# A change to a kernel

A Trainium2 kernel in raw Bass. Each change is traced through the code before it is run; then its result is given, and at the end why.

## The inputs

From the reference program:

~~~python
D_MODEL = 1024
BATCH = 1
SEQ = 256
DEPTH = 2
N_MIXERS = 4
D_FF = 2816
NORM_EPS = 1e-6
GN_EPS = 1e-5
ROPE_THETA = 10000.0
Q_BLOCK = 128
NEG_INF = -1e30
A_HEADS = 16
A_HEAD_DIM = 64
A_PATTERNS = ((128, 1), (512, 4), (2048, 16))
A_GROUPS = len(A_PATTERNS)
A_WIDTH = A_GROUPS * A_HEADS * A_HEAD_DIM
B_HEADS = 16
B_NOPE = 64
B_ROPE = 32
B_QK = B_NOPE + B_ROPE
B_VDIM = 64
B_Q_RANK = 384
B_KV_RANK = 256
C_HEADS = 8
C_KDIM = 128
C_VDIM = 256
C_CHUNK = 128
D_WIDTH = 1024
D_BLOCKS = 4
D_BLOCK = D_WIDTH // D_BLOCKS
D_CONV = 4
LRU_C = 8.0
f32 = jnp.float32
CTX_LEN = 256
GRID_W = 64
MLP_HIDDEN = 4 * D_MODEL
N_MOD = 6
NEG_INF_2 = -1e30
ATTN_HEADS = 16
ATTN_KV_HEADS = 4
ATTN_GROUP = ATTN_HEADS // ATTN_KV_HEADS
HEAD_DIM = D_MODEL // ATTN_HEADS
WINDOW = 128
ATTN_BLOCK = 128
ROPE_BASE = 10000.0
ROPE_AXIS_DIM = HEAD_DIM // 2
ROPE_FREQS = ROPE_AXIS_DIM // 2
GLA_HEADS = 4
GLA_KEY_DIM = D_MODEL // 2
GLA_VAL_DIM = D_MODEL
GLA_DK = GLA_KEY_DIM // GLA_HEADS
def setup_inputs(seed=0):
    out = dict(first_inputs(seed))
    for name, value in second_inputs(seed + 1).items():
        if name != "x":
            out[name + "_2"] = value
    return out
def setup_inputs(seed=0):
    import zlib
    import numpy as np
    out = dict(_drawn_inputs(seed))
    spreads = {}
    factors = {'a_q_gain': 5.801,
     'a_k_gain': 6.342,
     'b_q_a_gain': 6.968,
     'b_kv_a_gain': 3.906,
     'b_q_gain': 7.056,
     'b_k_gain': 6.516,
     'g_pre_mix_2': 5.454,
     'g_post_mix_2': 28.539,
     'g_pre_mlp_2': 23.847,
     'g_post_mlp_2': 31.843,
     'attn_sink_2': 8.0,
     'gla_gate_bias_2': 4.216,
     'gla_g_norm_2': 56.04}
    for name, (base, spread) in spreads.items():
        noise = np.random.default_rng([zlib.crc32(name.encode()), seed]).standard_normal(out[name].shape)
        drawn = base * np.exp(spread * noise) if base else spread * noise
        out[name] = jnp.asarray(drawn.astype(out[name].dtype))
    for name, factor in factors.items():
        out[name] = (out[name] * factor).astype(out[name].dtype)
    return out
~~~

## The kernel

This version passes the check below. Parts that the changes do not touch are left out, as marked.

~~~python
import math
import numpy as np
import concourse.bass as bass
import concourse.mybir as mybir
from concourse.alu_op_type import AluOpType as ALU
F32 = mybir.dt.float32
F32R = mybir.dt.float32r
I32 = mybir.dt.int32
ACT = mybir.ActivationFunctionType
AX = mybir.AxisListType.X
D = 1024
KT = 8
# ... lines 13 to 24 left out
MASK_A = 0
# ... lines 26 to 28 left out
AX_S = 1792
SEL = 1920
# ... lines 31 to 37 stand in the diff
    for tb in range(2):
        t = tb * 128 + p
        n = 128 * (tb + 1)
        s = np.arange(n)[None, :]
# ... lines 42 to 49 stand in the diff
        c[:, MASK_C + tb * 512 + 256:MASK_C + tb * 512 + 512] = np.where(np.abs(t - s) <= 128, 0.0, NEG)
    c[:, IDENT:IDENT + 128] = np.eye(128)
    inv = (np.float32(10000.0) ** (-np.arange(16, dtype=np.float32) * np.float32(2.0) / np.float32(32.0))).astype(np.float32)
    for tb in range(2):
# ... lines 54 to 66 left out
    for at, half in ((0, 32), (32, 16)):
# ... lines 68 to 74 left out
class Signal:
    def __init__(self, handle, step=1):
        self.handle, self.step, self.n, self.at = handle, step, 0, {}
        self.fresh = set()
    def up(self, key):
        assert key not in self.fresh, key
        self.fresh.add(key)
        self.n += self.step
        self.at[key] = self.n
        return self.handle, self.step
    def name(self, key):
        self.at[key] = self.n
class Idle:
    def then_inc(self, handle, step):
        return self
# ... lines 90 to 96 left out
    def wait_ge(self, signal, key):
        if self.counting:
            return
        value = signal.at[key]
        if self.past.get(signal, 0) < value:
            self.past[signal] = value
            self.e.wait_ge(signal.handle, value)
# ... lines 104 to 110 left out
class Program:
    def __init__(self, nc, A, out):
        self.nc, self.A, self.out = nc, A, out
# ... lines 114 to 117 left out
        self.lin, self.turned, self.summed, self.spread = s["lin"], s["turned"], s["summed"], s["spread"]
        self.scored, self.weighed, self.modded, self.gla_mm = s["scored"], s["weighed"], s["modded"], s["gla_mm"]
        self.hi, self.r_act, self.xh, self.hh, self.silu = s["hi"], s["r_act"], s["xh"], s["hh"], s["silu"]
        self.sq_act, self.evac, self.expd, self.a_step, self.y_act = s["sq_act"], s["evac"], s["expd"], s["a_step"], s["y_act"]
        self.lo, self.r_dve, self.col, self.xl, self.mean = s["lo"], s["r_dve"], s["col"], s["xl"], s["mean"]
        self.diag, self.rstd_, self.gated_, self.prod, self.res = s["diag"], s["rstd"], s["gated"], s["prod"], s["res"]
        self.maxed, self.rotated, self.emptied, self.o_done = s["maxed"], s["rotated"], s["emptied"], s["o_done"]
        self.v_step, self.y_dve, self.mod = s["v_step"], s["y_dve"], s["mod"]
        self.ones, self.sq, self.powd, self.mul, self.hl = s["ones"], s["sq"], s["powd"], s["mul"], s["hl"]
        self.p_step, self.norm, self.res_pool = s["p_step"], s["norm"], s["res_pool"]
        self.ld_x, self.ld_ctx, self.ld_rows, self.ld_ident, self.ld_consts = (s[n] for n in LOADS[:5])
        self.ld_gains, self.ld_pos, self.ld_masks, self.ld_gate, self.store = s["ld_gains"], s["ld_pos"], s["ld_masks"], s["ld_gate"], s["store"]
        self.place()
        self.stream = []
        for counting in (True, False):
# ... lines 133 to 136 left out
            self.pe, self.act, self.dve, self.pool, self.sp = (engine(e) for e in (nc.tensor, nc.scalar, nc.vector, nc.gpsimd, nc.sync))
# ... lines 138 to 143 left out
    def place(self):
        nc = self.nc
        at = (nc.sbuf_base + 63) // 64 * 64
# ... lines 147 to 171 left out
        self.TMP = f("TMP", 4096)[:]
# ... lines 173 to 178 stand in the diff
        self.FRQ = f("FRQ", 48)[:]
        self.ONES = f("ONES", 128)[:]
# ... lines 181 to 187 stand in the diff
        self.MR = f("MR", 512)[:]
        self.TR = self.small[:, 0:8]
# ... lines 190 to 197 left out
        self.PS = nc.alloc_psum_tensor("PS", [128, 8, 512], F32)
        I = self.CST
        self.ident = I[:, IDENT:IDENT + 128]
        self.phase_views()
    def phase_views(self):
        v, H, X0, X1 = self.view, self.h_at, self.x_at, self.x_at + 16384
        self.stage = [v(base, at, [128, 2048]).rearrange("p (b d) -> p b d", b=2) for base, at in ((X0, 2048), (H, 0))]
        self.rows = v(H, 2048, [128, 384]).rearrange("p (a b) -> p a b", a=3)
# ... lines 206 to 208 left out
        self.aV = [v(H, 1536 * i, [128, 1536]).rearrange("p (g c) -> p g c", g=3) for i in range(2)]
# ... lines 210 to 215 stand in the diff
        self.bCL = v(H, 1280, [128, 1280], F32R).rearrange("p (k t) -> p k t", k=5)
# ... lines 217 to 260 left out
        self.ang_r, self.sn, self.hs = self.ang[:, 224:320], self.ang[:, 320:416], self.ang[:, 416:512]
# ... lines 262 to 323 left out
    def sync_program(self):
        self.start_sp()
        sp, masks = self.sp, {}
        at = [c for c, (src, nk, nn, tag) in enumerate(self.stream) if tag == "grid"][0]
# ... lines 328 to 335 left out
    def load_weights(self, c):
        src, nk, nn, tag = self.stream[c]
# ... lines 338 to 341 left out
    def pe_chunk(self, src, nk, nn, tag=""):
# ... lines 343 to 349 left out
    def act_begin(self, n=1, held=0):
        act = self.act
        for i in range(n):
            self.act_begun += 1
            while self.act_split < len(self.parted) and self.parted[self.act_split] < self.act_begun + AHEAD - (held if i + 1 == n else 0):
                q = self.act_split
                j = self.parted[q]
                _, nk, nn, _ = self.stream[j]
# ... lines 358 to 362 left out
    def dve_begin(self, n=1, held=0):
        dve = self.dve
        for i in range(n):
            self.dve_begun += 1
            while self.dve_split < len(self.parted) and self.parted[self.dve_split] < self.dve_begun + AHEAD - (held if i + 1 == n else 0):
                q = self.dve_split
                j = self.parted[q]
                _, nk, nn, _ = self.stream[j]
# ... lines 371 to 377 left out
    def empties(self, banks, *by):
        for b in banks:
            self.bank[b] = by
    def mm(self, out, l, r, start, stop, skip=False):
        return self.pe.e.matmul(out, l, r, start=start, stop=stop, skip_group_check=skip)
# ... lines 383 to 401 left out
    def pe_linear(self, src, x, b0, T, name, tag="", mid=None):
# ... lines 403 to 406 left out
        for k0 in range(0, nk_all, step):
            nk = min(step, nk_all - k0)
# ... lines 409 to 427 left out
    def pe_tokens(self, src, tag, h, b, at, name, wtag=""):
# ... lines 429 to 431 left out
        for tb in range(2):
# ... lines 433 to 444 left out
        for tb in range(2):
# ... lines 446 to 455 left out
        for tb in range(2):
# ... lines 457 to 465 left out
        for tb in range(2):
# ... lines 467 to 482 left out
        for tb in range(2):
# ... lines 484 to 488 left out
    def pool_fold(self, SQ, key):
        pool = self.pool
        pool.e.tensor_tensor(SQ[:, 0:2], SQ[:, 0:2], SQ[:, 2:4], ALU.add).then_inc(*self.p_step.up(("fold", key)))
        pool.wait_ge(self.p_step, ("fold", key))
        pool.e.tensor_tensor(SQ[:, 0], SQ[:, 0], SQ[:, 1], ALU.add).then_inc(*self.sq.up(key))
    def tiles(self, t):
        return t.rearrange("p (k t) -> p k t", k=KT)
    def feed_act(self, tag, q, slot, at, ready, free):
# ... lines 497 to 502 left out
        for k in range(4 * q, 4 * q + 4):
            act.e.activation(self.XH[slot][:, k, :], R[:, k, :], ACT.Copy, scale=self.COL[:, at + k:at + k + 1]).then_inc(*self.xh.up((tag, k)))
# ... lines 505 to 524 left out
    def res_dve(self, tag, half, factor):
# ... lines 526 to 528 left out
        dve.e.scalar_tensor_tensor(r, self.PS[:, b0:b0 + 4, 0:256], factor, r, ALU.mult, ALU.add).then_inc(*self.res.up((tag, half)))
# ... lines 530 to 533 left out
    SIZES = [sum(r for _, _, r in group) for group in ROWS]
    def start_sp(self):
        sp, A = self.sp, self.A
        by_tokens = lambda a: a.rearrange("(b p) d -> p b d", p=128)
        sp.e.dma_start(self.CST[:, IDENT:CONST_W], A["const"][:, IDENT:CONST_W]).then_inc(*self.ld_ident.up("ident"))
        sp.e.dma_start(self.stage[1], by_tokens(A["x"][0])).then_inc(*self.ld_x.up("x"))
        for i, group in enumerate(self.ROWS):
            at = 0
            for n, pat, r in group:
                sp.e.dma_start(self.rows[at:at + r, i, :], A[n].rearrange(pat, p=128)).then_inc(*self.ld_rows.up(n))
                at += r
        self.ld_rows.name("rows")
        for c in range(FIRST):
# ... lines 547 to 557 stand in the diff
    def start_pool(self):
        pool = self.pool
# ... lines 560 to 564 left out
    def start_pe(self):
        pe = self.pe
        pe.wait_ge(self.ld_rows, "rows")
        pe.wait_ge(self.ld_ident, "ident")
        for i, n in enumerate(self.SIZES):
            self.tr(self.PS[:, 4 + i, 0:n], self.rows[0:n, i, :], n).then_inc(*self.turned.up(("rows", i)))
# ... lines 571 to 581 left out
    def residual_act(self, h):
        act = self.act
        for k2 in (0, 2):
            act.wait_ge(self.turned, ("residual", h, k2))
            act.e.activation(self.R[:, h, 2 * k2:2 * k2 + 2, :].rearrange("p k t -> p (k t)"), self.PS[:, k2, :], ACT.Copy).then_inc(*self.r_act.up((h, k2)))
# ... lines 587 to 595 left out
    def start_dve(self):
        dve, at = self.dve, 0
        for i, n in enumerate(self.SIZES):
            dve.wait_ge(self.turned, ("rows", i))
# ... lines 600 to 613 left out
        act.e.activation(self.hs, self.ang_r, ACT.Sin, scale=0.5).then_inc(*self.a_step.up("half"))
# ... lines 615 to 626 left out
        hs = self.ang[:, 416:512]
        cs = self.ang[:, 512:608].rearrange("p (b f) -> p b f", b=2)
        self.sn, self.hs, self.ang_r = self.ang[:, 320:416], hs, r
        def chain(key):
            dve.wait_ge(self.v_step, key)
        up = lambda key: self.v_step.up(key)
# ... lines 633 to 730 left out
        nxt, slot, at = self.FEEDS[s]
# ... lines 732 to 742 left out
                act.e.activation(self.tiles(self.TMP[:, 2048:4096])[:, 4 * half:4 * half + 4, :], self.R[:, 1, 4 * half:4 * half + 4, :], ACT.Square).then_inc(*self.sq_act.up(("grid", half)))
# ... lines 744 to 746 left out
        dve, tag, PS = self.dve, f"f{s}", self.PS
# ... lines 748 to 770 left out
        nxt, slot, at = self.FEEDS[s]
# ... lines 772 to 841 left out
    def modulation_pe(self):
        pe, PS = self.pe, self.PS
# ... lines 844 to 851 left out
        before = None
        for l in range(2):
            w = self.A["w_mod_2"][l]
            for n in range(12):
                for k0 in (0, 4):
                    c, wr, _ = self.pe_chunk(w[k0 * 128:k0 * 128 + 512, n * 512:n * 512 + 512], 4, 512, "mod")
# ... lines 858 to 868 left out
                before = (l, n)
# ... lines 870 to 893 left out
    def modulation_dve(self):
        dve = self.dve
        def turn(l, n, b2):
            bm = self.COL[:, 112 + 48 * l + 4 * n:116 + 48 * l + 4 * n].unsqueeze(2).to_broadcast([128, 4, 2])
            dve.wait_ge(self.modded, (l, n))
            dve.e.tensor_tensor(self.MOD[:, l, 4 * n:4 * n + 4, :], self.PS[:, b2, 0:8].rearrange("p (n s) -> p n s", s=2), bm, ALU.add).then_inc(*self.mod.up((l, n, "sum")))
            g = {1: (0, 48, 1.0), 2: (1, 64, 0.0), 4: (2, 80, 1.0), 5: (3, 96, 0.0)}.get(n // 2)
            if n % 2 and g:
# ... lines 902 to 904 left out
                dve.e.scalar_tensor_tensor(self.MA[:, l, a], self.MOD[:, l, 4 * n - 4:4 * n + 4, :], plus, col, ALU.add, ALU.mult).then_inc(*self.mod.up((l, n, "gain")))
            self.mod.name((l, n))
        b2 = yield
        before = None
        for l in range(2):
            for n in range(12):
# ... lines 911 to 914 left out
                before = (l, n)
                b2 = yield
        turn(*before, b2)
# ... lines 918 to 929 left out
    def turn_o_act(self, tag, h):
        act = self.act
        for k2 in range(4):
            act.wait_ge(self.turned, (tag, "o", k2))
            act.e.activation(self.XH[h][:, 2 * k2:2 * k2 + 2, :].rearrange("p k t -> p (k t)"), self.PS[:, k2, :], ACT.Copy).then_inc(*self.xh.up((tag, 2 * k2)))
    def turn_o_dve(self, tag, h):
        dve = self.dve
        for k2 in range(4):
            o = slice(2 * k2, 2 * k2 + 2)
# ... lines 939 to 957 left out
    def attn_out_pool(self, tag, nxt):
# ... lines 959 to 969 stand in the diff
            b = i % 2
# ... lines 971 to 974 left out
                self.empties([7], (self.mean, "dil"))
# ... lines 976 to 982 stand in the diff
                for tb in range(2):
                    o = pair * 256 + tb * 128
                    m = self.tr(PS[:, b, o:o + 128], QR[kind][:, tb * 256 + pair * 128:tb * 256 + pair * 128 + 128])
# ... lines 986 to 1015 stand in the diff
                    m = self.tr(PS[:, b, i * 128:i * 128 + 128], self.aSM[u][:, (c0 + i) * 128:(c0 + i) * 128 + 128])
                m.then_inc(*self.turned.up(("dil", "p", hs, s, c0)))
# ... lines 1018 to 1033 stand in the diff
            m.then_inc(*self.weighed.up(("dil", hs, s)))
        for hs in range(-1, 4):
            for i in range(10):
                if hs + 1 < 4 and i < 9:
# ... lines 1038 to 1049 stand in the diff
                self.empties([7], (self.o_done, ("dil", hs)))
        self.attn_out_pe("dil", self.aO, (self.o_done, ("dil", 3)), w_out)
    def dilated_act(self):
        act, PS = self.act, self.PS
        nm, den, sq = self.small[:, 34:36], self.small[:, 40:48], self.aT[0]
        squared = None
        def proj(hs, i):
            nonlocal squared
            g, kind = divmod(i, 3)
            b, hb = i % 2, hs % 2
            act.wait_ge(self.lin, ("dil", hs, i))
            if kind == 2:
# ... lines 1062 to 1064 left out
                for tb in range(2):
                    t = act.e.activation(self.aV[hb][:, g, 256 * tb:256 * tb + 256], PS[:, b, 256 * tb:256 * tb + 256], ACT.Copy, scale=self.TR[:, 4 + tb:5 + tb])
# ... lines 1067 to 1072 left out
        def turn(hs, i):
# ... lines 1074 to 1076 left out
                act.wait_ge(self.weighed, ("dil", hs - 2, 7))
# ... lines 1078 to 1084 stand in the diff
            if hs:
# ... lines 1086 to 1098 stand in the diff
                    self.act_begin()
                if hs + 1 < 4 and i in self.DIL_TURN:
# ... lines 1101 to 1110 stand in the diff
                    self.fill_act(0)
        self.attn_out_act("dil", "f1", 16)
    def dilated_dve(self):
        dve, PS = self.dve, self.PS
        ss, rs = self.small[:, 16:24], self.small[:, 24:32]
        mx, nm = self.small[:, 32:34], self.small[:, 34:36]
        den, rd = self.small[:, 40:48], self.small[:, 48:56]
# ... lines 1118 to 1120 left out
        def proj(hs, i):
            if (hs, i) == (0, 0):
                self.dve_mean("dil", 1, PS[:, 7, 256:258], "dil")
            if i % 3 < 2:
                dve.wait_ge(self.sq_act, ("dil", hs, i))
                if self.past_norm:
                    dve.wait_ge(self.norm, self.past_norm)
# ... lines 1128 to 1144 stand in the diff
            g, kind = divmod(i, 3)
# ... lines 1146 to 1150 left out
            dve.e.tensor_tensor(h8(XR[kind]), h8(PS[:, b, :]), rs.unsqueeze(2).to_broadcast([128, 8, 64]), ALU.mult).then_inc(*self.emptied.up(("dil", kind, hs, g)))
            dve.wait_ge(self.emptied, ("dil", kind, hs, g))
            dve.e.tensor_tensor(a, x, bc(C, 0, 64), ALU.mult).then_inc(*self.v_step.up(("dil", "cos", hs, i)))
            dve.wait_ge(self.v_step, ("dil", "cos", hs, i))
            dve.wait_ge(self.p_step, ("dil", "sin", hs, i))
            dve.e.tensor_tensor(q, q, a, ALU.add).then_inc(*self.rotated.up(("dil", kind, hs, g)))
        def turn_p(hs, s):
            u = s % 2
            dve.wait_ge(self.turned, ("dil", "p", hs, s, 0))
            if (hs, s) > (0, 1):
                dve.wait_ge(self.weighed, ("dil", hs, s - 2) if s > 1 else ("dil", hs - 1, s + 6))
            b = self.bank_of["dil", "p", hs, s, 0]
            dve.e.tensor_copy(self.aPT[u][:, 0:384], PS[:, b, 0:384]).then_inc(*self.emptied.up(("dil", "p", hs, s)))
        self.past_norm = None
        for hs in range(-1, 4):
            for i in range(10):
# ... lines 1167 to 1178 stand in the diff
                continue
# ... lines 1180 to 1188 left out
    def dilated_pool(self):
        pool = self.pool
        ss, rs = self.small[:, 16:24], self.small[:, 24:32]
# ... lines 1192 to 1197 left out
        for hs in range(4):
            for i in range(9):
                g, kind = divmod(i, 3)
# ... lines 1201 to 1210 left out
                pool.e.tensor_scalar(rs, ss, 1.0 / 64, EPS, ALU.mult, ALU.add).then_inc(*self.p_step.up(key("mean")))
# ... lines 1212 to 1214 left out
                pool.e.tensor_tensor(two(rs), two(rs), tr(4), ALU.mult).then_inc(*self.norm.up(("dil", hs, i)))
# ... lines 1216 to 1230 left out
    def latent_pe(self):
        pe, PS = self.pe, self.PS
# ... lines 1233 to 1235 left out
        spare = 1
# ... lines 1237 to 1244 left out
        for _ in range(FILL_LATENTS):
# ... lines 1246 to 1254 left out
        def up(src, kt0, nk, nn, b0, name):
            c, wh, wl = self.pe_chunk(src, nk, nn)
            for tb in range(2):
                xs = slice(tb * 128, tb * 128 + 128)
                for k in range(nk):
                    pe.wait_ge(self.lo, c)
                    pe.wait_ge(self.xl, ("latc", kt0 + k))
                    if k == 0:
                        self.pe_bank(b0 + tb)
                    m = self.mm3(PS[:, b0 + tb, 0:nn], (self.bCH[:, kt0 + k, xs], self.bCL[:, kt0 + k, xs]), (wh[:, k, :], wl[:, k, :]), k == 0, k == nk - 1)
            m.then_inc(*self.lin.up(c))
            self.lin.name(name)
# ... lines 1267 to 1278 left out
        def score(hs, hd):
            b = 4 + hd % 2
            q, k = self.bQK[hs % 2]
            self.pe_bank(b)
            for w in range(2):
                pe.wait_ge(self.evac, ("lat", w, hs, 1))
            for tb in range(2):
                o, n = 128 * tb, 128 + 128 * tb
                m = self.mm(PS[:, b, o:o + n], q[:, hd, tb * 128:tb * 128 + 128], k[:, hd, 0:n], True, True)
            m.then_inc(*self.scored.up(("lat", hs, hd)))
            self.empties([b], (self.maxed, ("lat", hs, hd)))
        def turn_p(hs, hd):
            nonlocal spare
            b = spare = 7 - spare
            pe.wait_ge(self.expd, ("lat", hs, hd))
            self.pe_bank(b)
            for i in range(3):
                m = self.tr(PS[:, b, i * 128:i * 128 + 128], self.bSM[hd % 2][:, i * 128:i * 128 + 128])
            m.then_inc(*self.turned.up(("lat", "p", hs, hd)))
            self.bank_of["lat", "p", hs, hd] = b
            self.empties([b], (self.emptied, ("lat", "p", hs, hd)))
        def pv(hs, hd):
            pe.wait_ge(self.emptied, ("lat", "p", hs, hd))
            pe.wait_ge(self.evac, ("lat", "v", hs))
            if hd == 0:
                self.pe_bank(7)
            for tb in range(2):
                for kb in range(tb + 1):
                    i = tb + kb
                    m = self.mm(PS[:, 7, tb * 256 + hd * 64:tb * 256 + hd * 64 + 64], self.bPT[hd % 2][:, i * 128:i * 128 + 128], self.bV[hs % 2][:, kb, hd, :], kb == 0, kb == tb)
            m.then_inc(*self.weighed.up(("lat", hs, hd)))
        for hs in range(-1, 4):
# ... lines 1311 to 1332 left out
    def latent_act(self):
        act, PS, sm, CQ = self.act, self.PS, self.small, self.bCQ
# ... lines 1335 to 1348 left out
        before = (self.evac, ("lat", "in", 2))
        for tb in range(2):
            for i, (a, z) in enumerate(((0, 384), (384, 640))):
                act.wait_ge(*before)
                act.e.activation(junk[:, 0:z - a], CQ[:, tb, a:z], ACT.Square, accum_out=ss[:, 2 * i + tb:2 * i + tb + 1]).then_inc(*self.sq_act.up(("lat", "c", tb, i)))
                before = (self.sq_act, ("lat", "c", tb, i))
        for tb in range(2):
            act.wait_ge(*before)
            act.e.activation(junk[:, 0:32], CQ[:, tb, 640:672], ACT.Square, accum_out=sskr[:, tb:tb + 1]).then_inc(*self.sq_act.up(("lat", "kr", tb)))
            before = (self.sq_act, ("lat", "kr", tb))
        for _ in range(FILL_LATENTS):
# ... lines 1360 to 1388 left out
        def score(hs, hd):
            u = hd % 2
            SM = self.bSM[u]
            act.wait_ge(self.v_step, ("lat", "neg", hs, hd))
            if hs:
                act.wait_ge(self.v_step, ("lat", "recip", hs - 1))
            for tb in range(2):
                o, n = 128 * tb, 128 + 128 * tb
                t = act.e.activation(SM[:, o:o + n], SM[:, o:o + n], ACT.Exp, bias=nm[:, 2 * u + tb:2 * u + tb + 1], accum_out=den[:, tb * 4 + hd:tb * 4 + hd + 1])
            t.then_inc(*self.expd.up(("lat", hs, hd)))
        self.act_settle()
        for hs in range(-1, 4):
# ... lines 1401 to 1418 left out
    def latent_dve(self):
        dve, PS, sm, CQ = self.dve, self.PS, self.small, self.bCQ
        rs, sskr = sm[:, 20:24], sm[:, 24:26]
        ss8, rs8 = [sm[:, 32:40], sm[:, 128:136]], [sm[:, 40:48], sm[:, 136:144]]
        mx, nm, den, rd = sm[:, 48:52], sm[:, 52:56], sm[:, 56:64], sm[:, 64:72]
# ... lines 1424 to 1433 left out
        for tb in range(2):
# ... lines 1435 to 1437 left out
        for _ in range(FILL_LATENTS):
# ... lines 1439 to 1482 left out
        def score(hs, hd):
            b, u = 4 + hd % 2, hd % 2
            SM = self.bSM[u]
            dve.wait_ge(self.scored, ("lat", hs, hd))
            if (hs, hd) > (0, 1):
                dve.wait_ge(self.turned, ("lat", "p", hs, hd - 2) if hd > 1 else ("lat", "p", hs - 1, hd + 2))
            for tb in range(2):
                o, n = 128 * tb, 128 + 128 * tb
                t = dve.e.tensor_tensor_reduce(SM[:, o:o + n], PS[:, b, o:o + n], self.CST[:, MASK_B + o:MASK_B + o + n], 1.0, -3e38, ALU.add, ALU.max, mx[:, 2 * u + tb:2 * u + tb + 1])
            t.then_inc(*self.maxed.up(("lat", hs, hd)))
            dve.wait_ge(self.maxed, ("lat", hs, hd))
            dve.e.tensor_scalar(nm[:, 2 * u:2 * u + 2], mx[:, 2 * u:2 * u + 2], -1.0, None, ALU.mult).then_inc(*self.v_step.up(("lat", "neg", hs, hd)))
        def turn_p(hs, hd):
            dve.wait_ge(self.turned, ("lat", "p", hs, hd))
            if (hs, hd) > (0, 1):
                dve.wait_ge(self.weighed, ("lat", hs, hd - 2) if hd > 1 else ("lat", hs - 1, hd + 2))
            b = self.bank_of["lat", "p", hs, hd]
            dve.e.tensor_copy(self.bPT[hd % 2], PS[:, b, 0:384]).then_inc(*self.emptied.up(("lat", "p", hs, hd)))
        for hs in range(-1, 4):
# ... lines 1502 to 1564 left out
        for hs in range(4):
# ... lines 1566 to 1609 left out
    def to_y_dve(self, key, half, h, p, lin, before):
        dve = self.dve
        y, _ = self.y_of(half, h)
# ... lines 1613 to 1735 left out
        PS = self.PS
# ... lines 1737 to 1798 left out
        PS = self.PS
# ... lines 1800 to 1884 left out
    def mlp_dve(self, l):
        per = 16 if l else 8
        for grp in range(32 // per):
# ... lines 1888 to 1891 left out
            before = lambda half, h: self.y_made(grp == 1, ("mlp", l, grp - 1, half, h))
# ... lines 1893 to 1933 left out
    def grid_pe(self):
        pe, PS, TMP = self.pe, self.PS, self.TMP
# ... lines 1936 to 1978 left out
        spare = 3
# ... lines 1980 to 1996 left out
        def score(g, i):
            seg, hd, o = self.GRID_STEPS[i]
            pair, j = divmod(hd, 2)
            n = 512 if seg else 256
            rows = slice(64 * j, 64 * j + 64)
            tb = 2 * seg + o
            b = 4 + i % 2
            pe.wait_ge(self.evac, ("grid", "q", g, pair))
            pe.wait_ge(self.emptied, ("grid", "k", 3))
            self.pe_bank(b)
            self.mm(PS[:, b, 0:n], self.cQT[g % 2][rows, pair, tb * 128:tb * 128 + 128], self.cKT[rows, g, 0:n], True, True).then_inc(*self.scored.up(("grid", g, i)))
            self.empties([b], (self.maxed, ("grid", g, i)))
        def turn_p(g, i):
            nonlocal spare
            n = 4 if self.GRID_STEPS[i][0] else 2
            b = spare = self.GRID_SPARE[spare]
            pe.wait_ge(self.expd, ("grid", g, i))
            self.pe_bank(b)
            for k in range(n):
                m = self.tr(PS[:, b, k * 128:k * 128 + 128], self.cSM[i % 2][:, k * 128:k * 128 + 128])
            m.then_inc(*self.turned.up(("grid", "p", g, i)))
            self.bank_of["grid", "p", g, i] = b
            self.empties([b], (self.emptied if i % 2 else self.evac, ("grid", "p", g, i)))
        def pv(g, i):
            seg, hd, o = self.GRID_STEPS[i]
            n = 4 if seg else 2
            pe.wait_ge(self.emptied if i % 2 else self.evac, ("grid", "p", g, i))
            pe.wait_ge(self.evac, ("grid", "in", 5, 1))
            if i % 8 == 0:
                self.pe_bank(7)
            for k in range(n):
                m = self.mm(PS[:, 7, o * 256 + hd * 64:o * 256 + hd * 64 + 64], self.cPT[i % 2][:, k * 128:k * 128 + 128], self.cV[:, k, g * 64:g * 64 + 64], k == 0, k == n - 1)
            m.then_inc(*self.weighed.up(("grid", g, i)))
            if i % 8 == 7:
                self.empties([7], (self.o_done, ("grid", g, seg)))
        for _ in queries(0):
# ... lines 2033 to 2049 left out
    def grid_act(self):
        act, PS, TMP = self.act, self.PS, self.TMP
# ... lines 2052 to 2056 left out
        self.prenorm_act("grid", 1, 0, 0, self.tiles(TMP[:, 0:2048]))
# ... lines 2058 to 2064 left out
        act.e.activation(xr, PS[:, 1, :], ACT.Copy).then_inc(*self.evac.up(("grid", "in", 4, 1)))
        act.wait_ge(self.lin, ("grid", "in", 5))
        for h in range(2):
            act.e.activation(self.cV[:, 2 * h:2 * h + 2, :].rearrange("p b c -> p (b c)"), PS[:, 2 + h, :], ACT.Copy).then_inc(*self.evac.up(("grid", "in", 5, h)))
        self.act_begin()
        def queries(g):
# ... lines 2071 to 2081 left out
            act.e.activation(qf[s][:, 0:2, :].rearrange("p b n -> p (b n)"), PS[:, 0, :], ACT.Copy).then_inc(*self.evac.up(("grid", "in", g, 0)))
            act.wait_ge(self.p_step, ("grid", "turn", g - 1 if g else 4, 1))
            act.e.activation(xr, PS[:, 1, :], ACT.Copy).then_inc(*self.evac.up(("grid", "in", g, 1)))
# ... lines 2085 to 2087 left out
            for pair in range(2):
                act.wait_ge(self.turned, ("grid", "q", g, pair))
                if g > 1:
                    act.wait_ge(self.weighed, ("grid", g - 2, 15))
                act.e.activation(self.cQT[s][:, pair, :], PS[:, self.bank_of["grid", "q", g, pair], :], ACT.Copy).then_inc(*self.evac.up(("grid", "q", g, pair)))
        def score(g, i):
            seg, hd, o = self.GRID_STEPS[i]
            u, n = i % 2, 512 if seg else 256
            act.wait_ge(self.v_step, ("grid", "neg", g, i))
            if g:
                act.wait_ge(self.v_step, ("grid", "recip", g - 1, seg))
            act.e.activation(self.cSM[u][:, 0:n + 1], self.cSM[u][:, 0:n + 1], ACT.Exp, bias=nm[:, u:u + 1], scale=0.125, accum_out=dens[seg][:, 4 * o + hd:4 * o + hd + 1]).then_inc(*self.expd.up(("grid", g, i)))
        def turn_p(g, i):
            if i % 2:
                return
            n = 4 if self.GRID_STEPS[i][0] else 2
            act.wait_ge(self.turned, ("grid", "p", g, i))
            if (g, i) > (0, 1):
                act.wait_ge(self.weighed, ("grid", g, i - 2) if i > 1 else ("grid", g - 1, i + 14))
            act.e.activation(self.cPT[0][:, 0:n * 128], PS[:, self.bank_of["grid", "p", g, i], 0:n * 128], ACT.Copy).then_inc(*self.evac.up(("grid", "p", g, i)))
        for _ in queries(0):
            pass
        for g in range(4):
            nxt = queries(g + 1) if g < 3 else iter(())
            for i in range(18):
                if i < 16:
                    score(g, i)
                if i % 2 == 1:
                    next(nxt, None)
                if 1 <= i < 17:
                    turn_p(g, i - 1)
            for _ in nxt:
# ... lines 2120 to 2123 left out
    def grid_dve(self):
        dve, PS = self.dve, self.PS
# ... lines 2126 to 2132 stand in the diff
        self.prenorm_dve("grid", 1, 0, 0, self.tiles(self.TMP[:, 0:2048]), [(self.res, ("f3", 1))])
        for g in range(4):
            dve.wait_ge(self.turned, ("grid", "k", g))
            dve.e.tensor_copy(self.cKT[:, g, :], PS[:, 4 + g % 2, :]).then_inc(*self.emptied.up(("grid", "k", g)))
        self.dve_begin()
        def score(g, i):
            seg, hd, o = self.GRID_STEPS[i]
            b, u, n = 4 + i % 2, i % 2, 512 if seg else 256
            SM = self.cSM[u]
            col = sk8[:, 4 * g + hd:4 * g + hd + 1]
            dve.wait_ge(self.scored, ("grid", g, i))
            dve.wait_ge(self.ld_masks, "grid")
            dve.wait_ge(self.v_step, ("grid", "sink"))
            if (g, i) > (0, 1):
                dve.wait_ge(self.turned, ("grid", "p", g, i - 2) if i > 1 else ("grid", "p", g - 1, i + 14))
            dve.e.tensor_tensor_reduce(SM[:, 0:n], PS[:, b, 0:n], self.CST[:, 512 * o:512 * o + n], 1.0, col, ALU.add, ALU.max, mx[:, u:u + 1]).then_inc(*self.maxed.up(("grid", g, i)))
            dve.e.tensor_copy(SM[:, n:n + 1], col)
            dve.wait_ge(self.maxed, ("grid", g, i))
            dve.e.tensor_scalar(nm[:, u:u + 1], mx[:, u:u + 1], -0.125, None, ALU.mult).then_inc(*self.v_step.up(("grid", "neg", g, i)))
        def turn_p(g, i):
            if i % 2 == 0:
                return
            n = 4 if self.GRID_STEPS[i][0] else 2
            dve.wait_ge(self.turned, ("grid", "p", g, i))
            if (g, i) > (0, 1):
                dve.wait_ge(self.weighed, ("grid", g, i - 2) if i > 1 else ("grid", g - 1, i + 14))
            dve.e.tensor_copy(self.cPT[1][:, 0:n * 128], PS[:, self.bank_of["grid", "p", g, i], 0:n * 128]).then_inc(*self.emptied.up(("grid", "p", g, i)))
        def pv(g, i):
            if i % 8 < 7:
                return
            seg = i // 8
            dve.wait_ge(self.weighed, ("grid", g, i))
            dve.e.reciprocal(rd, dens[seg]).then_inc(*self.v_step.up(("grid", "recip", g, seg)))
            dve.wait_ge(self.v_step, ("grid", "recip", g, seg))
            for o in range(2):
                dst = self.cO[:, 2 * seg + o, g * 256:g * 256 + 256].rearrange("p (h d) -> p h d", h=4)
                t = dve.e.tensor_tensor(dst, PS[:, 7, o * 256:o * 256 + 256].rearrange("p (h d) -> p h d", h=4),
                                        rd[:, 4 * o:4 * o + 4].unsqueeze(2).to_broadcast([128, 4, 64]), ALU.mult)
            t.then_inc(*self.o_done.up(("grid", g, seg)))
# ... lines 2172 to 2209 left out
                pool.e.tensor_tensor(x[:, b], x[:, b], C[:, b].unsqueeze(1).to_broadcast([128, 4, 64]), ALU.mult).then_inc(*self.p_step.up(("grid", "cos", n, b)))
# ... lines 2211 to 2215 left out
    def gla_sp(self):
        sp, A = self.sp, self.A
# ... lines 2218 to 2228 left out
    def gla_pe(self):
        pe, PS = self.pe, self.PS
# ... lines 2231 to 2239 left out
        for k in range(KT):
            xh, xl, _ = self.x_both(("mlp0n1", "mlp0n0"))(k)
# ... lines 2242 to 2282 left out
        def chunks(h, d):
# ... lines 2284 to 2294 left out
            for i in range(4):
# ... lines 2296 to 2302 left out
                else:
                    c = i - 1 if d == 0 else 4 - i
                    rows = slice(64 * (c % 2), 64 * (c % 2) + 64)
# ... lines 2306 to 2344 left out
        act, PS = self.act, self.PS
# ... lines 2346 to 2409 left out
        for _ in ahead:
# ... lines 2411 to 2439 left out
        dve, PS = self.dve, self.PS
# ... lines 2441 to 2492 left out
        for _ in ahead:
# ... lines 2494 to 2573 left out
        for _ in ahead:
# ... lines 2575 to 2607 left out
    def finish_sp(self):
        sp = self.sp
# ... lines 2610 to 2638 left out
~~~

## The check

Each version is built for the chip and then run in the instruction-level simulator with its race detector on. The run must end, and the outputs must be finite and agree with the reference within bounds. A version can fail by a data race, a semaphore race, a deadlock, NaN or inf, wrong values, a read of memory that it has not written, or a refusal by the build. The simulator fills memory that was never written with NaN and refuses most reads of bytes that still belong to an earlier tile. The race detector takes semaphore waits and drains, with what follows from them, as order. Queue order serves between TensorE's matmuls and transposes, except in the row-tile case below; on another engine it does not order a compute instruction's write after an earlier compute instruction's read, whatever the distance. It also counts as data races, when nothing orders them, two engines on one PSUM bank and 32-partition quadrant, reads included; two matmuls from different row tiles of one tiling mode into one bank and quadrant; and two Pool instructions in which different Q7 cores both read or both write the same 16 partitions, the cores being counted from each operand's start partition. A wait on an engine's compute instruction covers its earlier compute instructions. Most reads of SBUF or PSUM bytes last written under another tensor's name are refused, padding included.

## Change 1, to the kernel above

~~~diff
--- before.py
+++ after.py
@@ -31,7 +31,8 @@
 CONST_W = 1922
 MASK_C = 1922
 RESET = 2946
-CONST_ALL = 3458
+MASK_X = 3458
+CONST_ALL = 3714
 def constants():
     c = np.zeros((128, CONST_ALL), np.float32)
     p = np.arange(128)[:, None]
@@ -42,8 +43,10 @@
         causal = s <= t
         for g, (window, dil) in enumerate(((128, 1), (512, 4), (2048, 16))):
             ok = causal & (t - s <= window) & ((t - s) % dil == 0)
-            at = MASK_A + (0 if tb == 0 else 384) + g * n
+            at = MASK_A + (768 if tb == 0 else 0) + g * n
             c[:, at:at + n] = np.where(ok, 0.0, NEG)
+        if tb:
+            c[:, MASK_X:MASK_X + 256] = c[:, MASK_A + 512:MASK_A + 768]
         at = MASK_B + (0 if tb == 0 else 128)
         c[:, at:at + n] = np.where(causal, 0.0, NEG)
         s = np.arange(256)[None, :]
@@ -173,6 +176,7 @@
         self.std = f("std", 512)[:]
         self.rstd_at = at
         self.rstd = f("rstd", 512)[:]
+        self.XMASK = f("XMASK", 256)[:]
         self.cst_at = at
         self.CST = f("CST", CONST_W)[:]
         self.TRI = sb("TRI", [128, 256], I32, self.cst_at + 2048)[:]
@@ -181,7 +185,7 @@
         self.MH = f("MH", 16)[:]
         self.COL = f("COL", 240)[:]
         self.TAB = f("TAB", 2 * 4 * 64 + 2 * 2 * 96 + 2 * 2 * 32)[:]
-        self.small = f("small", 512)[:]
+        self.small = f("small", 256)[:]
         self.MOD = f("MOD", 192)[:].rearrange("p (l n s) -> p l n s", l=2, s=2)
         self.MA = f("MA", 128)[:].rearrange("p (l a k s) -> p l a k s", l=2, a=4, s=2)
         self.CS = f("CS", 256)[:].rearrange("p (k m) -> p k m", k=KT)
@@ -210,6 +214,7 @@
         self.aQK = [[v(H, 3072 + 1536 * (2 * i + w), [128, 1536]).rearrange("p (g c) -> p g c", g=3) for w in range(2)] for i in range(2)]
         self.aSM = [v(H, 9216 + 768 * i, [128, 768]) for i in range(2)]
         self.aPT = [v(H, 10752 + 768 * i, [128, 768]) for i in range(2)]
+        self.aM = [v(self.cst_at, MASK_A + 768, [128, 384]), [v(self.cst_at, MASK_A, [128, 768]), v(self.cst_at - 1024, 0, [128, 768])]]
         self.aO = v(X0, 0, [128, 2048]).rearrange("p (b d) -> p b d", b=2)
         self.aT = [v(X1, 512 * i, [128, 512]) for i in range(4)]
         self.bCH = v(H, 0, [128, 1280], F32R).rearrange("p (k t) -> p k t", k=5)
@@ -547,11 +552,12 @@
             self.load_weights(c)
         sp.e.dma_start(self.stage[0], by_tokens(A["ctx_2"][0])).then_inc(*self.ld_ctx.up("ctx"))
         sp.e.dma_start(self.CST[:, 0:IDENT], A["const"][:, 0:IDENT]).then_inc(*self.ld_consts.up("masks"))
+        sp.e.dma_start(self.XMASK, A["const"][:, MASK_X:MASK_X + 256]).then_inc(*self.ld_consts.up("mask before"))
         sp.e.dma_start(self.FRQ, A["freq"]).then_inc(*self.ld_consts.up("freq"))
         self.ld_consts.name("consts")
         for n, a, z in (("a_q_gain", 0, 64), ("a_k_gain", 64, 128), ("b_q_gain", 128, 224), ("b_k_gain", 224, 320)):
             sp.e.dma_start(self.gbc[:, a:z], A[n][0].partition_broadcast(128)).then_inc(*self.ld_gains.up(n))
-        sp.e.dma_start(self.small[:, 496:512], A["attn_sink_2"][0].partition_broadcast(128)).then_inc(*self.ld_gains.up("sink"))
+        sp.e.dma_start(self.small[:, 232:248], A["attn_sink_2"][0].partition_broadcast(128)).then_inc(*self.ld_gains.up("sink"))
         self.ld_gains.name("gains")
         with self.nc.allow_non_contiguous_dma(reason="256 positions"):
             sp.e.dma_start(self.posi, A["positions"][0].rearrange("(b p) -> p b", p=128)).then_inc(*self.ld_pos.up("pos"))
@@ -959,11 +965,19 @@
         for half in range(2):
             self.feed_pool(nxt, half, [(self.res, (tag, half))], [])
     DIL_TURN = {2: (0, 0), 4: (1, 0), 5: (0, 1), 7: (1, 1), 8: (0, 2), 9: (1, 2)}
+    def dil_step(self, s):
+        pair, r = divmod(s, 4)
+        tb, j = divmod(r, 2)
+        flat = self.PS[:, 2:5, :].rearrange("p b n -> p (b n)")
+        at = (768 if tb else 1024) * j
+        return 2 * pair + j, tb, flat[:, at:at + 384 * (tb + 1)]
+    def dil_order(self, s):
+        return (2, 0, 1) if s % 4 == 3 else (0, 1, 2)
     def dilated_pe(self):
         pe, PS = self.pe, self.PS
         w_in, w_out = self.A["a_w_in"][0], self.A["a_w_out"][0]
         QR = [self.TMP[:, 1024 + 512 * i:1536 + 512 * i] for i in range(2)]
-        spare = 3
+        spare = 5
         def proj(hs, i):
             g, kind = divmod(i, 3)
             c0 = kind * 3072 + g * 1024 + hs * 256
@@ -976,7 +990,7 @@
         def turn(hs, i):
             nonlocal spare
             kind, g = self.DIL_TURN[i]
-            b = spare = 9 - spare
+            b = spare = 11 - spare
             pe.wait_ge(self.rotated, ("dil", kind, hs, g))
             self.pe_bank(b)
             for pair in range(2):
@@ -986,30 +1000,34 @@
             m.then_inc(*self.turned.up(("dil", kind, hs, g)))
             self.bank_of["dil", kind, hs, g] = b
             self.empties([b], (self.evac, ("dil", kind, hs, g)))
-        def score(hs, s):
-            hd, tb = divmod(s, 2)
-            pair, j = divmod(hd, 2)
-            hb, u = hs % 2, s % 2
+        def scores(hs, s0):
+            hb, tb = hs % 2, s0 // 2 % 2
             n = 128 * (tb + 1)
-            rows = slice(64 * j, 64 * j + 64)
-            b = 2 + 2 * u
-            flat = PS[:, b:b + 2, :].rearrange("p b n -> p (b n)")
-            banks = [b, b + 1] if tb else [b]
-            for x in banks:
+            for x in (2, 3, 4) if tb else (2, 4):
                 self.pe_bank(x)
-            for g in range(3):
-                q = self.aQK[hb][0][rows, g, pair * 256 + tb * 128:pair * 256 + tb * 128 + 128]
-                k = self.aQK[hb][1][rows, g, pair * 256:pair * 256 + n]
-                pe.wait_ge(self.evac, ("dil", 0, hs, g))
-                pe.wait_ge(self.evac, ("dil", 1, hs, g))
-                m = self.mm(flat[:, g * n:g * n + n], q, k, True, True)
-            m.then_inc(*self.scored.up(("dil", hs, s)))
-            self.empties(banks, (self.maxed, ("dil", hs, s)))
+            for i in range(3):
+                for s in (s0, s0 + 1):
+                    hd, _, out = self.dil_step(s)
+                    pair, j = divmod(hd, 2)
+                    rows = slice(64 * j, 64 * j + 64)
+                    g = self.dil_order(s)[i]
+                    q = self.aQK[hb][0][rows, g, pair * 256 + tb * 128:pair * 256 + tb * 128 + 128]
+                    k = self.aQK[hb][1][rows, g, pair * 256:pair * 256 + n]
+                    for p in range(3):
+                        pe.wait_ge(self.evac, ("dil", 0, hs, p))
+                        pe.wait_ge(self.evac, ("dil", 1, hs, p))
+                    m = self.mm(out[:, i * n:i * n + n], q, k, True, True)
+                    if i == 2:
+                        m.then_inc(*self.scored.up(("dil", hs, s)))
+            self.empties([2], (self.maxed, ("dil", hs, s0)))
+            self.empties([4], (self.maxed, ("dil", hs, s0 + 1)))
+            if tb:
+                self.empties([3], (self.maxed, ("dil", hs, s0 + 1)))
         def turn_p(hs, s):
             nonlocal spare
-            u, n = s % 2, 3 * (s % 2 + 1)
+            u, n = s % 2, 3 * (s // 2 % 2 + 1)
             for c0 in range(0, n, 3):
-                b = spare = 9 - spare
+                b = spare = 11 - spare
                 pe.wait_ge(self.expd, ("dil", hs, s))
                 self.pe_bank(b)
                 for i in range(3):
@@ -1018,16 +1036,17 @@
                 self.bank_of["dil", "p", hs, s, c0] = b
                 self.empties([b], (self.evac if c0 else self.emptied, ("dil", "p", hs, s)))
         def pv(hs, s):
-            hd, tb = divmod(s, 2)
+            hd, tb, _ = self.dil_step(s)
             u, hb = s % 2, hs % 2
             nk = tb + 1
             for i in range(3 * nk):
-                g, kb = divmod(i, nk)
+                o, kb = divmod(i, nk)
+                g = self.dil_order(s)[o]
                 pe.wait_ge(self.emptied, ("dil", "p", hs, s))
                 if tb:
                     pe.wait_ge(self.evac, ("dil", "p", hs, s))
                 pe.wait_ge(self.evac, ("dil", "v", hs, g))
-                if s < 2:
+                if s == 0:
                     self.pe_bank(7)
                 m = self.mm(PS[:, 7, tb * 256 + hd * 64:tb * 256 + hd * 64 + 64], self.aPT[u][:, i * 128:i * 128 + 128],
                             self.aV[hb][:, g, kb * 256 + hd * 64:kb * 256 + hd * 64 + 64], i == 0, i == 3 * nk - 1)
@@ -1038,12 +1057,14 @@
                     proj(hs + 1, i)
                 if hs + 1 < 4 and i in self.DIL_TURN:
                     turn(hs + 1, i)
-                if hs >= 0 and i < 8:
-                    score(hs, i)
-                if hs >= 0 and 1 <= i < 9:
+                if hs >= 0 and i in (0, 2, 4, 6):
+                    scores(hs, i)
+                if hs >= 0 and i in (1, 3, 5, 7):
                     turn_p(hs, i - 1)
-                if hs >= 0 and i >= 2:
+                    turn_p(hs, i)
+                if hs >= 0 and i in (2, 4, 6, 8):
                     pv(hs, i - 2)
+                    pv(hs, i - 1)
                 if hs == 3 and i in FILL_DILATED:
                     self.pe_mods.send((0, 1))
             if hs >= 0:
@@ -1078,7 +1099,7 @@
             b = self.bank_of["dil", kind, hs, g]
             act.e.activation(self.aQK[hs % 2][kind][:, g, :], PS[:, b, :], ACT.Copy).then_inc(*self.evac.up(("dil", kind, hs, g)))
         def score(hs, s):
-            hd, tb = divmod(s, 2)
+            hd, tb, _ = self.dil_step(s)
             u = s % 2
             SM = self.aSM[u][:, 0:384 * (tb + 1)]
             act.wait_ge(self.v_step, ("dil", "neg", hs, s))
@@ -1086,13 +1107,13 @@
                 act.wait_ge(self.v_step, ("dil", "recip", hs - 1))
             act.e.activation(SM, SM, ACT.Exp, bias=nm[:, u:u + 1], accum_out=den[:, tb * 4 + hd:tb * 4 + hd + 1]).then_inc(*self.expd.up(("dil", hs, s)))
         def turn_p(hs, s):
-            if s % 2 == 0:
+            if s // 2 % 2 == 0:
                 return
             act.wait_ge(self.turned, ("dil", "p", hs, s, 3))
             if (hs, s) > (0, 1):
                 act.wait_ge(self.weighed, ("dil", hs, s - 2) if s > 1 else ("dil", hs - 1, s + 6))
             b = self.bank_of["dil", "p", hs, s, 3]
-            act.e.activation(self.aPT[1][:, 384:768], PS[:, b, 0:384], ACT.Copy).then_inc(*self.evac.up(("dil", "p", hs, s)))
+            act.e.activation(self.aPT[s % 2][:, 384:768], PS[:, b, 0:384], ACT.Copy).then_inc(*self.evac.up(("dil", "p", hs, s)))
         for hs in range(-1, 4):
             for i in range(10):
                 if hs + 1 < 4 and i < 9:
@@ -1101,10 +1122,12 @@
                     turn(hs + 1, i)
                 if hs + 1 < 4 and i < 9:
                     proj(hs + 1, i)
-                if hs >= 0 and i < 8:
+                if hs >= 0 and i in (0, 2, 4, 6):
                     score(hs, i)
-                if hs >= 0 and 1 <= i < 9:
+                    score(hs, i + 1)
+                if hs >= 0 and i in (1, 3, 5, 7):
                     turn_p(hs, i - 1)
+                    turn_p(hs, i)
                 if hs >= 0:
                     self.act_settle()
                 if hs == 3 and i in FILL_DILATED:
@@ -1128,17 +1151,15 @@
                 self.past_norm = ("dil", hs, i)
                 dve.e.tensor_reduce(ss, h8(self.aT[0]), AX, ALU.add).then_inc(*self.v_step.up(("dil", "sum", hs, i)))
         def score(hs, s):
-            tb, u = s % 2, s % 2
-            n = 128 * (tb + 1)
-            b = 2 + 2 * u
-            flat = PS[:, b:b + 2, :].rearrange("p b n -> p (b n)")
-            SM = self.aSM[u][:, 0:3 * n]
-            mask = self.CST[:, MASK_A + 384 * tb:MASK_A + 384 * tb + 3 * n]
+            u = s % 2
+            hd, tb, PSM = self.dil_step(s)
+            SM = self.aSM[u][:, 0:384 * (tb + 1)]
+            mask = self.aM[1][u] if tb else self.aM[0]
             dve.wait_ge(self.scored, ("dil", hs, s))
             dve.wait_ge(self.ld_consts, "consts")
             if (hs, s) > (0, 1):
-                dve.wait_ge(self.turned, ("dil", "p", hs, s - 2, 3 * tb) if s > 1 else ("dil", "p", hs - 1, s + 6, 3 * tb))
-            dve.e.tensor_tensor_reduce(SM, flat[:, 0:3 * n], mask, 1.0, -3e38, ALU.add, ALU.max, mx[:, u:u + 1]).then_inc(*self.maxed.up(("dil", hs, s)))
+                dve.wait_ge(self.turned, ("dil", "p", hs, s - 2, 3 - 3 * tb) if s > 1 else ("dil", "p", hs - 1, s + 6, 3))
+            dve.e.tensor_tensor_reduce(SM, PSM, mask, 1.0, -3e38, ALU.add, ALU.max, mx[:, u:u + 1]).then_inc(*self.maxed.up(("dil", hs, s)))
             dve.wait_ge(self.maxed, ("dil", hs, s))
             dve.e.tensor_scalar(nm[:, u:u + 1], mx[:, u:u + 1], -1.0, None, ALU.mult).then_inc(*self.v_step.up(("dil", "neg", hs, s)))
         def rotate(hs, i):
@@ -1167,12 +1188,14 @@
                 if hs + 1 < 4 and i < 9:
                     self.dve_begin()
                     proj(hs + 1, i)
-                if hs >= 0 and i < 8:
+                if hs >= 0 and i in (0, 2, 4, 6):
                     score(hs, i)
+                    score(hs, i + 1)
                 if hs + 1 < 4 and i < 9 and i % 3 < 2:
                     rotate(hs + 1, i)
-                if hs >= 0 and 1 <= i < 9:
+                if hs >= 0 and i in (1, 3, 5, 7):
                     turn_p(hs, i - 1)
+                    turn_p(hs, i)
                 if hs == 3 and i in FILL_DILATED:
                     self.dve_mods.send(1)
             if hs < 0:
@@ -2126,7 +2149,7 @@
         sk8 = self.small[:, 88:104]
         mx, nm = self.small[:, 104:106], self.small[:, 106:108]
         dens, rd = [self.small[:, 160 + 8 * i:168 + 8 * i] for i in range(2)], self.small[:, 116:124]
-        dve.e.tensor_scalar(sk8, self.small[:, 496:512], 8.0, None, ALU.mult).then_inc(*self.v_step.up(("grid", "sink")))
+        dve.e.tensor_scalar(sk8, self.small[:, 232:248], 8.0, None, ALU.mult).then_inc(*self.v_step.up(("grid", "sink")))
         self.dve_begin()
         self.dve_mean("grid", 1, PS[:, 4:6, 0], ("grid", 1))
         self.dve_spread("grid", 1, 4)
~~~

### Trace

1. The hunks, in order.
- Constants: adds MASK_X=3458 and CONST_ALL=3714, moves the tb=0 dilated mask to column 768 and the tb=1 mask to 0..767, and copies its third group to MASK_X.
- place: a new XMASK (256 fp32) directly before CST; small shrinks from 512 to 256.
- phase_views: aM, three views at cst_at+3072, cst_at and cst_at-1024.
- start_sp: an XMASK DMA; the sink goes to small[232:248].
- dil_step/dil_order: steps become (pair, tb, j), with outputs across banks 2, 3 and 4.
- PE: the spare pair becomes 5/6, `score` becomes paired `scores`, turn_p and pv are reindexed.
- ACT and DVE: the same reindexing, and the mask read moves from `self.CST[...]` to `self.aM`.
- grid_dve: the sink is read from small[232:248].

2. Space. XMASK adds 1024 bytes and small gives back 1024, so growth is nil. Printed small columns reach 175 (`160 + 8 * i`, i=1), latent columns reach 143, and the sink sits at 232..247, inside 256. Uses of small in left-out lines cannot be checked. The write and the grid read of the sink agree.

3. Mask layout. For tb=1, n=256 and groups lie at 0, 256 and 512. For tb=0, n=128 and they lie at 768, 896 and 1024, ending at 1152. The size is 768+384, the same 1152 as before, so MASK_B need not move. MASK_X holds group 2, columns 512..767. The view at cst_at-1024 covers XMASK (256 columns), then CST columns 0..511, giving groups 2, 0, 1. That matches `dil_order` for s%4==3. Values are right if the bytes may be read.

4. Are the mask bytes loaded in time? The DMA "mask before" goes up on ld_consts before `self.ld_consts.name("consts")`, and DVE waits on "consts". The count includes both mask loads and freq, so its total means every one has landed. Ordering closes.

5. Steps. s=0: pair 0, tb 0, j 0, hd 0, flat[0:384], bank 2. s=1: hd 1, flat[1024:1408], bank 4. s=2: hd 0, tb 1, flat[0:768], bank 2 and half of bank 3. s=3: hd 1, tb 1, flat[768:1536], the other half of bank 3 and bank 4. s=7: pair 1, tb 1, hd 3. Each matmul stays in one bank.

6. Does PE reuse banks too early? scores(hs,2) takes banks 2, 3 and 4. Bank 2 waits on maxed s=0 and bank 4 on maxed s=1. At scores(hs,4), banks 2 and 4 wait on maxed s=2 and s=3. Bank 3 is next used at scores(hs,6), after maxed s=3, which covers DVE's earlier read for s=2. Reuse closes.

7. Does PE still write bank 3 while DVE reads it for s=2? The issue order is s2 i0 bank 2, s3 i0 bank 3, s2 i1 bank 2, s3 i1 bank 4, s2 i2 bank 3, s3 i2 bank 4. The scored increment for s=2 sits on s2 i2. A wait on it covers s3 i0, and only bank 4 is written later. That closes.

8. Are the two writes into bank 3 ordered with each other? s3 i0 uses rows 64..127 and writes columns 256..511 of bank 3; s2 i2 uses rows 0..63 and writes columns 0..255. All 128 output partitions are common. These are different row tiles in one bank and quadrants. The Trainium skill's PSUM page says software must synchronise different row tiles on one bank. The only waits between them are on evac, already met, and none is on s3 i0. The check excepts row tiles from queue order. This is a possible PSUM race, first at scores(0,2).

9. Transposes and pv. spare starts at 5, so `11 - spare` gives 6, 5, 6, clear of banks 2 to 4. turn_p on tb=0 makes one transpose group, on tb=1 two. DVE waits for c0=3-3*tb: for s=2 (tb 1) it waits on s=0's c0=0; for s=4 (tb 0) on s=2's c0=3; for s=0 of the next hs on s+6=6, tb 1, c0=3. All those keys exist.

10. aPT reuse. DVE and ACT wait on weighed s-2, and pv(s-2) is issued an iteration earlier than the matching transposes or in the preceding pair. At i=3 turn_p(2) needs weighed 0, issued by pv at i=2. ACT writes aPT[s%2][384:768] for tb=1, and pv waits on its evac. No cycle appears.

11. pv claims bank 7 once at s=0. Later accumulations use separate column ranges with the same group count. With s=3, i=0..5 gives o=0, 0, 1, 1, 2, 2 and g=2, 2, 0, 0, 1, 1, matching the probabilities. o_done still follows weighed 7.

12. Who wrote the mask bytes, under which name? `dma_start(self.CST[:, 0:IDENT]...)` writes under "CST", and `dma_start(self.XMASK, ...)` under "XMASK". The old reader used `self.CST[...]`. The new reader takes `v(self.cst_at, ...)` and `v(self.cst_at - 1024, 0, [128, 768])`. The body of view is left out. Still, the last view spans bytes written under two distinct names, so no single tensor name can match both. Nothing printed rewrites those bytes through aM, and semaphores do not change ownership.

13. When is it met? If view makes its own tensor, as its base, offset, shape and dtype suggest, aM[0] is refused at DVE score(0,0), before step 8's matmuls. If views at cst_at somehow passed as CST, aM[1][1] would still be refused at score(0,3), unless step 8's race ended the run first.

14. Weighing. Index arithmetic, handshakes and mask values hold. Two faults stand: the cross-name mask read, which the check refuses and which should be met at the first dilated score, and the bank 3 writes from two row tiles just after. The forecast is a refused read of bytes belonging to another tensor, with the PSUM race as the main alternative.

Verdict before the run: it reads memory that it has not written, or goes out of bounds (chance of passing: 12 in 100).

### Result

The version read memory that it had not written, or went out of bounds.

~~~text
RuntimeError: Attempt to read data for sbuf tensor al17_101 (id: 58) accessed memory that's potentially conflicting with
  - CST_73 (line 152, 
~~~

## Trying a fix

Steps 12 and 13 found it: al17_101 is an `aM` tensor, refused over CST_73; the message is cut after "line 152,". Mask bytes must be written and read under one name. Step 8's bank 3 pair, hidden behind it, also lacks a wait.

~~~diff
--- before.py
+++ after.py
@@ -177,7 +177,7 @@
         self.rstd_at = at
         self.rstd = f("rstd", 512)[:]
-        self.XMASK = f("XMASK", 256)[:]
-        self.cst_at = at
-        self.CST = f("CST", CONST_W)[:]
+        self.cst_at = at + 1024
+        self.XMASK = f("CST", CONST_W + 256)[:]
+        self.CST = self.XMASK[:, 256:256 + CONST_W]
         self.TRI = sb("TRI", [128, 256], I32, self.cst_at + 2048)[:]
         self.FRQ = f("FRQ", 48)[:]
@@ -215,5 +215,5 @@
         self.aSM = [v(H, 9216 + 768 * i, [128, 768]) for i in range(2)]
         self.aPT = [v(H, 10752 + 768 * i, [128, 768]) for i in range(2)]
-        self.aM = [v(self.cst_at, MASK_A + 768, [128, 384]), [v(self.cst_at, MASK_A, [128, 768]), v(self.cst_at - 1024, 0, [128, 768])]]
+        self.aM = [self.CST[:, MASK_A + 768:MASK_A + 1152], [self.CST[:, MASK_A:MASK_A + 768], self.XMASK[:, 0:768]]]
         self.aO = v(X0, 0, [128, 2048]).rearrange("p (b d) -> p b d", b=2)
         self.aT = [v(X1, 512 * i, [128, 512]) for i in range(4)]
@@ -553,5 +553,5 @@
         sp.e.dma_start(self.stage[0], by_tokens(A["ctx_2"][0])).then_inc(*self.ld_ctx.up("ctx"))
         sp.e.dma_start(self.CST[:, 0:IDENT], A["const"][:, 0:IDENT]).then_inc(*self.ld_consts.up("masks"))
-        sp.e.dma_start(self.XMASK, A["const"][:, MASK_X:MASK_X + 256]).then_inc(*self.ld_consts.up("mask before"))
+        sp.e.dma_start(self.XMASK[:, 0:256], A["const"][:, MASK_X:MASK_X + 256]).then_inc(*self.ld_consts.up("mask before"))
         sp.e.dma_start(self.FRQ, A["freq"]).then_inc(*self.ld_consts.up("freq"))
         self.ld_consts.name("consts")
@@ -1017,5 +1017,9 @@
                         pe.wait_ge(self.evac, ("dil", 0, hs, p))
                         pe.wait_ge(self.evac, ("dil", 1, hs, p))
+                    if tb and i == 2:
+                        pe.wait_ge(self.scored, ("dil", "half", hs, s0 + 1))
                     m = self.mm(out[:, i * n:i * n + n], q, k, True, True)
+                    if tb and i == 0 and s != s0:
+                        m.then_inc(*self.scored.up(("dil", "half", hs, s)))
                     if i == 2:
                         m.then_inc(*self.scored.up(("dil", hs, s)))
~~~

One CST tensor of 2178 columns now holds both loads, and all three masks are slices of it, so the names agree. The addresses and the space total stay. The new wait orders the two row tiles in bank 3; its 8 extra increments of `scored` come from PE in program order, before the counts DVE waits for. What remains is left-out code: other uses of `small` beyond column 255, of `CONST_ALL`, or of bank 3. A pass is likely. Chance of passing: 77 in 100.

The patched version passed the check.

The run confirms that the shared tensor and the added wait pass together; neither was tested alone, and nothing was run on a chip. The tensor hunks keep the same bytes under one name, which only satisfies the check; the wait really orders the bank 3 writes. In each pair with `tb` set, the third matmul of s=2 or s=6 now waits for its partner's matmul at i=0. That "addresses and the space total stay" rests on `f`, left out.

## Why change 1 failed

The deciding rule is the check's: most reads of SBUF or PSUM bytes last written under another tensor's name are refused, this mask read among them. Before the change the kernel read `self.CST[:, MASK_A + 384 * tb:...]`, a slice under the written name. The first dilated reduce is likely the one refused.

Before the change no step shared a score bank with the next one, and the `maxed` wait stood between a bank's uses by different row halves.

A chip would not be harmed by the name fault: `dve.wait_ge(self.ld_consts, "consts")` already covers both mask loads, and the addresses hold the intended values, so only the checker objects. The row tiles are different: by the Trainium skill's PSUM page, such a pair can collide on a chip.

The trace in hindsight. The forecast was right, by the right cause. Steps 12 and 13 decided it. They rested on the left-out body of `view`; the refusal, and its absence once the masks became slices of CST, bear out that it makes a tensor of its own. Step 13's choice of `score(0, 0)` stays likely, and its fallback at `score(0, 3)` was not run.

Step 2 left unseen uses of `small` open; the passing run met no fault there. Step 11's `o_done` claim rests on left-out lines.

Step 8's race follows from the check's rule, but no run showed it: the first run ended with the refused read. The patched version lacks it: the matmul of s=3, i=0 increments `("dil", "half", hs, s)`, and PE waits on that before s=2, i=2 writes bank 3.

To carry over. When a change moves a read from a slice of the loaded tensor to a hand-placed view of the same address, check which tensor name the bytes were written under, even where the address, values and semaphore wait are all right. When matmuls from different row tiles of one tiling mode write one PSUM bank and quadrant, look for a semaphore wait between them.
